# A change to a kernel

A Trainium2 kernel in raw Bass. Each change is traced through the code before it is run; then its result is given, and at the end why.

## The inputs

From the reference program:

~~~python
D_MODEL = 1024
BATCH = 1
SEQ = 256
DEPTH = 2
HGRN_HEADS = 4
HGRN_DIM = 128
HGRN_WIDTH = HGRN_HEADS * HGRN_DIM
RET_HEADS = 4
RET_DIM = 128
RET_WIDTH = RET_HEADS * RET_DIM
SWA_Q_HEADS = 8
SWA_KV_HEADS = 2
SWA_DIM = 64
SWA_Q_WIDTH = SWA_Q_HEADS * SWA_DIM
SWA_KV_WIDTH = SWA_KV_HEADS * SWA_DIM
WINDOW = 128
SWA_BLOCK = 128
N_BRANCHES = 3
CHUNK = 64
ROPE_THETA = 10000.0
N_MEM = 256
X_HEADS = 4
X_DIM = D_MODEL // X_HEADS
PEER_HEADS = 8
PEER_N_KEYS = 128
PEER_N_EXPERTS = PEER_N_KEYS * PEER_N_KEYS
PEER_TOPK = 16
PEER_QDIM = 256
PEER_HALF = PEER_QDIM // 2
PEER_TOK_BLOCK = 128
EPS = 1e-6
NEG_BIG = -1e30
TINY = 1e-30
IN_SIZES = (HGRN_WIDTH,) * 4 + (RET_WIDTH,) * 4 + (SWA_Q_WIDTH, SWA_KV_WIDTH, SWA_KV_WIDTH, N_BRANCHES * D_MODEL)
IN_COLS = int(sum(IN_SIZES))
IN_SPLITS = tuple(int(c) for c in np.cumsum(IN_SIZES)[:-1])
kernel_name = 'hybrid_hgrn2_retnet_swa_peer'
_drawn_inputs = setup_inputs
def setup_inputs(seed: int = 0) -> dict:
    key = jax.random.key(seed)
    ks = jax.random.split(key, 24)
    f32 = jnp.float32
    nrm = lambda k, shape, scale: jax.random.normal(k, shape, f32) * scale
    gain = lambda k, shape: 1.0 + 0.02 * jax.random.normal(k, shape, f32)
    offset = jax.random.randint(ks[2], (BATCH, 1), 0, 4096, dtype=jnp.int32)
    positions = offset + jnp.arange(SEQ, dtype=jnp.int32)[None, :]
    return {
        'x': nrm(ks[0], (BATCH, SEQ, D_MODEL), 1.0),
        'mem': nrm(ks[1], (BATCH, N_MEM, D_MODEL), 1.0),
        'positions': positions,
        'ln_mix': gain(ks[3], (DEPTH, D_MODEL)),
        'w_in': nrm(ks[4], (DEPTH, D_MODEL, IN_COLS), D_MODEL ** -0.5),
        'lb_param': nrm(ks[5], (DEPTH, HGRN_WIDTH), 1.0),
        'hgrn_norm': gain(ks[6], (DEPTH, HGRN_WIDTH)),
        'swa_sinks': nrm(ks[7], (DEPTH, SWA_Q_HEADS), 0.5),
        'w_br_hgrn': nrm(ks[8], (DEPTH, HGRN_WIDTH, D_MODEL), HGRN_WIDTH ** -0.5),
        'w_br_ret': nrm(ks[9], (DEPTH, RET_WIDTH, D_MODEL), RET_WIDTH ** -0.5),
        'w_br_swa': nrm(ks[10], (DEPTH, SWA_Q_WIDTH, D_MODEL), SWA_Q_WIDTH ** -0.5),
        'w_out': nrm(ks[11], (DEPTH, D_MODEL, D_MODEL), D_MODEL ** -0.5),
        'ln_xq': gain(ks[12], (DEPTH, D_MODEL)),
        'ln_xkv': gain(ks[13], (DEPTH, D_MODEL)),
        'w_xq': nrm(ks[14], (DEPTH, D_MODEL, D_MODEL), D_MODEL ** -0.5),
        'w_xk': nrm(ks[15], (DEPTH, D_MODEL, D_MODEL), D_MODEL ** -0.5),
        'w_xv': nrm(ks[16], (DEPTH, D_MODEL, D_MODEL), D_MODEL ** -0.5),
        'w_xo': nrm(ks[17], (DEPTH, D_MODEL, D_MODEL), D_MODEL ** -0.5),
        'ln_ffn': gain(ks[18], (DEPTH, D_MODEL)),
        'peer_wq': nrm(ks[19], (DEPTH, D_MODEL, PEER_HEADS * PEER_QDIM), D_MODEL ** -0.5),
        'peer_keys': nrm(ks[20], (DEPTH, 2, PEER_HEADS, PEER_N_KEYS, PEER_HALF), PEER_HALF ** -0.5),
        'peer_u': nrm(ks[21], (DEPTH, PEER_N_EXPERTS, D_MODEL), D_MODEL ** -0.5),
        'peer_v': nrm(ks[22], (DEPTH, PEER_N_EXPERTS, D_MODEL), PEER_HEADS ** -0.5),
        'ln_final': gain(ks[23], (D_MODEL,)),
    }
def setup_inputs(seed=0):
    import zlib
    import numpy as np
    out = dict(_drawn_inputs(seed))
    spreads = {}
    factors = {'swa_sinks': 4.165, 'ln_xq': 3.651, 'ln_xkv': 3.042, 'ln_final': 2.904}
    for name, (base, spread) in spreads.items():
        noise = np.random.default_rng([zlib.crc32(name.encode()), seed]).standard_normal(out[name].shape)
        drawn = base * np.exp(spread * noise) if base else spread * noise
        out[name] = jnp.asarray(drawn.astype(out[name].dtype))
    for name, factor in factors.items():
        out[name] = (out[name] * factor).astype(out[name].dtype)
    return out
~~~

## The kernel

This version passes the check below. Parts that the changes do not touch are left out, as marked.

~~~python
from contextlib import ExitStack
import numpy as np
import concourse.bass as bass
from concourse import mybir
ALU = mybir.AluOpType
ACT = mybir.ActivationFunctionType
AX = mybir.AxisListType
F32 = mybir.dt.float32
F32R = mybir.dt.float32r
BF16 = mybir.dt.bfloat16
I32 = mybir.dt.int32
U32 = mybir.dt.uint32
P = 128
D = 1024
KC = D // P
T = 256
NT = T // P
DEPTH = 2
# ... lines 19 to 21 left out
HEADS = 4
SWA_DIM = 64
N_MEM = 256
# ... lines 25 to 27 left out
NK = 128
SLOTS = 4
AHEAD = 96
BATCH = 4
# ... lines 32 to 44 left out
G_OUT, G_XK, G_XQ, G_XV, G_XO = 19, 21, 23, 25, 27
G_WQ = 29
G_AHEAD = 33
G_MAIN = G_AHEAD + AHEAD // SLOTS
N_MAIN = (NK - AHEAD) // 2
G_TAIL = G_MAIN + N_MAIN
N_TAIL = AHEAD // SLOTS
GROUPS = G_TAIL + N_TAIL
T_RQ, T_RV, T_RG, T_SQ, T_SKV, T_HF, T_HQ, T_HI, T_HG, T_GATE = 0, 8, 12, 16, 20, 24, 28, 32, 36, 40
T_LATE = 64
# ... lines 55 to 64 stand in the diff
    lin[-1] = 1
    ret = (10000.0 ** (-lin.astype(np.float64))).astype(f)
    swa = (10000.0 ** (-np.arange(0, SWA_DIM, 2) / SWA_DIM)).astype(f)
    freq = np.stack([np.tile(ret, 2), np.tile(swa, 4)], 1)
    def rotation(dim):
        r = np.zeros((P, P), f)
        for p in range(P):
            half = (p % dim) < dim // 2
# ... lines 73 to 95 left out
def build(nc, a):
    ctx = ExitStack()
    with ctx:
        def sb(name, shape, dt=F32):
            return ctx.enter_context(nc.sbuf_tensor(name, shape, dt))
        sems = {}
        def sem(name):
            if name not in sems:
                sems[name] = ctx.enter_context(nc.semaphore(name))
            return sems[name]
# ... lines 106 to 110 left out
        with nc.sbuf_tensor("o_r", [P, 6144], F32R) as o_r:
            pass
        o_f = sb("o_f", [P, 6144])
        freq = sb("freq", [P, 2])
        ident = sb("ident", [P, P])
        iota = sb("iota", [P, P], BF16)
        iota_f = sb("iota_f", [P, P])
        ones = sb("ones", [P, P])
        zeros = sb("zeros", [P, P], BF16)
        smalls = sb("smalls", [P, DEPTH, 44])
        small = sb("small", [P, 44])
        gains = {"mix": 0, "xq": 8, "xkv": 16, "ffn": 24}
        hgain = small[:, 32:36]
        sink = small[:, 36:44]
        lower_all = sb("lower_all", [P, DEPTH, HEADS])
# ... lines 126 to 132 stand in the diff
        mx = sb("mx", [P, 8])
        rsum = sb("rsum", [P, 8])
        esink = sb("esink", [P, 8])
        arena = sb("arena", [P, 27392])
        def part(at, *shape, dt=F32, of=arena):
            n = int(np.prod(shape)) // (2 if dt is BF16 else 1)
            v = of[:, at:at + n]
            if of is arena and dt is not F32:
                v = v.bitcast(dt)
            if len(shape) == 1:
                return v
            names = "abcd"[:len(shape)]
            return v.rearrange(f"p ({' '.join(names)}) -> p {' '.join(names)}",
                               **{k: n for k, n in zip(names, shape)})
# ... lines 147 to 179 left out
        left = part(0, 4 * T)
        right = part(1024, 4 * T)
# ... lines 182 to 194 stand in the diff
        actv = part(0, AHEAD, T)
        kscore = part(10240, 2, NT, SLOTS, NK)
# ... lines 197 to 215 left out
        y_rows = part(0, NT, D)
        product = part(24576, T)
        lbp = part(P, DEPTH, HEADS)
        branch_r = [part(0, 3, HEADS, T, of=o_r), part(3072, 3, HEADS, T, of=o_r)]
        mn_r = [part(0, KC, N_MEM, of=o_r), part(2048, KC, N_MEM, of=o_r)]
        xo_r = mn_r
        hr = [h_r[:, 0], h_r[:, 1]]
# ... lines 223 to 228 stand in the diff
            return bank[:, 4 + n % 2, 0:T]
# ... lines 230 to 236 left out
        def loaded(eng, g, s):
            eng.wait_ge(sem(f"slot{s}_loaded"), (g + 1) * 16)
        def used(eng, g, s):
            eng.wait_ge(sem(f"slot{s}_used"), g + 2)
# ... lines 241 to 248 stand in the diff
                             ).then_inc(sem(f"slot{s}_loaded"), 16)
            for s in range(SLOTS):
                load(0, s)
            def refill(g, s):
                sp.wait_ge(sem(f"low{s}"), g)
                load(g, s)
            with sp.Fori(0, DEPTH) as l:
                def gate_tile(j, parity):
                    sp.wait_ge(sem("multiplied"), l * NK + j * GB - GB)
                    sp.dma_start(gate_tiles[:, parity], a["gates"][:, :, bass.ds(j * GB, GB), :].rearrange("c p b t -> p c b t")
                                 ).then_inc(sem(f"gate{parity}_loaded"), 16)
# ... lines 260 to 264 left out
                for parity in range(2):
                    sp.wait_ge(sem(f"gates_kept{parity}"), l * 128 + 144)
# ... lines 267 to 287 left out
                refills(GROUPS - 3, (0, 1))
                gate_tile(NK // GB - 1, 1)
                refills(GROUPS - 3, (2, 3))
# ... lines 291 to 300 stand in the diff
                pool.wait_ge(sem(f"high{s}"), g + 1)
                pool.tensor_tensor(w_lo[:, s, :], ring[:, s, :], w_hi[:, s, :], ALU.subtract
                                   ).then_inc(sem(f"low{s}"), 1)
            for s in range(SLOTS):
                low_part(0, s)
            with pool.Fori(0, DEPTH) as l:
                with pool.Fori(1, G_AHEAD + PURE + 1) as g:
                    for s in range(SLOTS):
                        low_part(l * GROUPS + g, s)
                for s in range(SLOTS):
# ... lines 311 to 318 stand in the diff
            def rms_sums(src, chunks, ready, at, out):
                pe.wait_ge(ready, at)
# ... lines 321 to 333 stand in the diff
                def settle():
                    pe.sem_inc(sem("pe_settled"), 1)
                def wait_tile(g, s):
                    pe.wait_ge(sem(f"low{s}"), l * GROUPS + g + 1)
                def bank_free(n):
                    pe.wait_ge(sem("bank_free"), l * TILES + n + 1)
                def all_free(n):
                    pe.wait_ge(sem("bank_free"), l * TILES + n + 2)
# ... lines 342 to 347 left out
                def feature_tile(g, s, n, src, norm=None, pairs=None):
                    wait_tile(g, s)
                    bank_free(n)
                    for k in range(KC):
                        if norm is not None:
                            ev("h_ready", norm * KC + k + 1, 3 * KC)
                        if pairs and k % 2 == 0:
                            ev(pairs, k // 2 + 1, KC // 2)
                        m = product3(tile_out(s), weights(s, k), [v[:, k, :] for v in src], k == 0, k == KC - 1)
                    m.then_inc(sem(f"slot{s}_used"), 1)
                def token_pair(g, s, n, src):
                    wait_tile(g, s)
                    wait_tile(g, s + 1)
                    for t in range(NT):
# ... lines 362 to 366 left out
                        m.then_inc(sem("token_half") if t == 0 else sem(f"slot{s}_used"), 1)
# ... lines 368 to 370 left out
                def group(g, n, tile, src):
                    for s in range(SLOTS):
                        tile(g, s, n + s, src)
                def groups(g0, count, n0, tile, src):
# ... lines 375 to 381 stand in the diff
                ev("rope_tables", 32, 32)
                all_free(T_RV)
                for n, src in enumerate((rq, rk)):
# ... lines 385 to 399 left out
                pe.sem_inc(sem("slot3_used"), 1)
# ... lines 401 to 446 left out
                    m.then_inc(sem("win_summed"), 1)
# ... lines 448 to 456 stand in the diff
                for s in (0, 1):
                    feature_tile(G_GATE + 1, s, T_GATE + 4 + s, hr)
# ... lines 459 to 483 left out
                def branch_group(b):
                    all_free(T_BR[b])
                    ev("branch_low", (1, 3, 4)[b], 4)
                    for s in range(SLOTS):
# ... lines 488 to 493 left out
                        m.then_inc(sem(f"slot{s}_used"), 1)
# ... lines 495 to 500 left out
                rms_sums(span.rearrange("p (h t) -> p h t", h=HEADS), HEADS, sem("hgrn_squared"), l + 1, bank[:, 2, 0:T]
# ... lines 502 to 504 left out
                settle()
                with pe.Fori(0, 2) as i:
                    for s in range(SLOTS):
# ... lines 508 to 515 stand in the diff
                xs = four.rearrange("p b (c m) -> p (b c) m", c=2)
# ... lines 517 to 535 left out
                for k in range(KC):
# ... lines 537 to 540 left out
                                      start=(c == 0), stop=(c == 1))
# ... lines 542 to 548 stand in the diff
                                     start=False, stop=True, skip_group_check=True)
# ... lines 550 to 556 left out
                square_sum(KC - 1).then_inc(sem("summed"), 1)
                def key_scores(i, r):
                    pe.wait_ge(sem("bank_free"), l * TILES + T_WQ + (i * 2 + r + 1) * SLOTS + 2)
# ... lines 560 to 617 left out
                def down(g, s, n, parity):
                    wait_tile(g, s)
                    pe.wait_ge(sem("gated"), l * NK + n + 1)
                    for t in range(NT):
                        for u, v in ((0, 0), (1, 0), (0, 1)):
                            for half in range(2):
# ... lines 624 to 630 stand in the diff
                        up(G_MAIN + i, 2 * r, AHEAD + i * 2 + r, r)
                        down(G_MAIN + i, 2 * r + 1, i * 2 + r, r)
                settle()
                with pe.Fori(0, N_TAIL) as i:
                    for s in range(SLOTS):
# ... lines 636 to 663 stand in the diff
            act.sem_inc(sem("keys_read"), 2)
# ... lines 665 to 678 stand in the diff
                def copied(n):
                    act.wait_ge(sem("bank_free"), l * TILES + n + 2)
                def split_next(g, s):
                    used(act, l * GROUPS + g, s)
                    high_part(l * GROUPS + g + 1, s)
                def parts(src, dst, made, at, per, done):
                    ev(made, at, per)
                    act.activation(dst, src, ACT.Copy).then_inc(sem(done), 1)
# ... lines 687 to 699 stand in the diff
                                   ).then_inc(sem("bank_free"), 1)
                    high_part(l * GROUPS + g + 1, s)
                def evac_group(g, out, n0=0):
                    for s in range(SLOTS):
                        evac(g, s, out(n0 + s))
# ... lines 705 to 710 left out
                def by_feature(dst):
                    return lambda n: dst[:, bass.ds(n, 1), :]
                def evac_pair(g, s, pair, dst, cols=2 * P):
                    ev("token_half", pair + 1, PAIRS)
                    act.activation(dst(0), tile_out(0)[:, 0:cols], ACT.Copy).then_inc(sem("bank_free"), 1)
                    used(act, l * GROUPS + g, s)
                    act.activation(dst(1), tile_out(1)[:, 0:cols], ACT.Copy).then_inc(sem("bank_free"), 1)
                    act.sem_inc(sem(f"slot{s + 1}_used"), 1)
# ... lines 719 to 737 left out
                act.sem_inc(sem("bank_free"), 1)
# ... lines 739 to 743 left out
                act.activation(rrms, pview(0, 2, "p (h t) -> p h t", h=HEADS), ACT.Sqrt, bias=eps[:, :],
                               scale=1.0 / P).then_inc(sem("ret_rooted"), 1)
# ... lines 746 to 755 left out
                def window_turned(half):
                    ev("win_turned", half + 1, 2)
                    act.activation(wpt, bank[:, 0:4, 0:3 * P], ACT.Copy).then_inc(sem("win_turned_out"), 1)
                def window_out(half):
                    ev("win_summed", half + 1, 2)
                    p0 = half * SWA_DIM
# ... lines 762 to 767 stand in the diff
                def gate_out(q):
                    evac(G_GATE + q // SLOTS, q % SLOTS, gates[:, q:q + 1, :])
# ... lines 770 to 772 left out
                copied(T_HI)
# ... lines 774 to 779 stand in the diff
                ev("forget")
# ... lines 781 to 814 left out
                split_next(G_BR0, 1)
                gates_on(GATES_OF[2], SLOTS)
# ... lines 817 to 823 stand in the diff
                    evac(G_LATE, s, gates[:, GATES_OF[2] + SLOTS + s:GATES_OF[2] + SLOTS + s + 1, :])
# ... lines 825 to 830 left out
                parts(hgo, branch_r[0][:, 2, :, :], "hgrn_out", 1, 1, "branch_high")
                for s in range(1, SLOTS):
# ... lines 833 to 854 stand in the diff
                for c in range(8):
                    act.activation(xp[:, c, :], xs[:, c, :], ACT.Exp, bias=negm[:, c:c + 1],
                                   scale=(2 * P) ** -0.5, accum_out=rsum[:, c:c + 1]).then_inc(sem("x_exp"), 1)
# ... lines 858 to 863 left out
                for b in range(4):
                    parts(xs[:, 2 * b:2 * b + 2, :], xo_r[0][:, 2 * b:2 * b + 2, :], "x_summed", b + 1, 4, "xo_high")
# ... lines 866 to 874 stand in the diff
                    def scores_out(r):
                        act.wait_ge(sem("keys_scored"), l * 4 + i * 2 + r + 1)
                        act.wait_ge(sem("keys_read"), l * 4 + i * 2 + r + 1)
                        act.activation(kscore[:, r], bank[:, 2 * r:2 * r + 2, :].rearrange("p t (k n) -> p t k n", k=SLOTS),
                                       ACT.Copy).then_inc(sem("keys_out"), 1)
# ... lines 880 to 928 left out
                def gated_high(m, parity):
                    act.wait_ge(sem("multiplied"), l * NK + m + 1)
# ... lines 931 to 933 left out
                with act.Fori(0, N_MAIN) as i:
                    for r in range(2):
                        gated_high(i * 2 + r + 1, 1 - r)
                        gelu(G_MAIN + i, 2 * r, r, TURN + i * 2 + r)
                        split_next(G_MAIN + i, 2 * r + 1)
                def tail(i, last):
# ... lines 940 to 953 stand in the diff
            def link(ins):
# ... lines 955 to 966 stand in the diff
                link(dve.tensor_tensor(top, top, lbp[:, d, :], ALU.max))
            for d in range(DEPTH):
                link(dve.tensor_tensor(lower_all[:, d, :], lbp[:, d, :], top, ALU.subtract))
            dve.sem_inc(sem("lb_shifted"), 1)
# ... lines 971 to 977 left out
            link(dve.tensor_copy(lower_all[:, 0, :], lbp[:, 0, :]))
            for d in range(1, DEPTH):
# ... lines 980 to 987 stand in the diff
                dve.wait_ge(sem("inverted"), n + 1)
                for k in range(KC):
                    dve.scalar_tensor_tensor(h[:, k, :], x[:, k, :], gain[:, k:k + 1], rinv[:, :],
                                             ALU.mult, ALU.mult).then_inc(sem(done), 1)
# ... lines 992 to 995 left out
            with dve.Fori(0, DEPTH) as l:
                chained = [0]
                def link(ins):
                    chained[0] += 1
                    ins.then_inc(sem("chain"), 1)
                    dve.wait_ge(sem("chain"), l * CHAIN + chained[0])
                def ev(name, n=1, per=1):
                    dve.wait_ge(sem(name), l * per + n)
                def settle():
                    dve.sem_inc(sem("settled"), 1)
                def out_of_banks(n):
                    dve.wait_ge(sem("bank_free"), l * TILES + n + 2)
                def low_of(dst, src, hi, high, at, per, done):
                    ev(high, at, per)
                    dve.tensor_tensor(dst, src, hi, ALU.subtract).then_inc(sem(done), 1)
# ... lines 1011 to 1017 left out
                gain = {k: small[:, n:n + KC] for k, n in gains.items()}
# ... lines 1019 to 1061 left out
                dve.tensor_tensor(rrms, rrms, rgs, ALU.mult).then_inc(sem("ret_out"), 1)
# ... lines 1063 to 1100 left out
                dve.sem_inc(sem("level_ready"), 1)
# ... lines 1102 to 1118 left out
                    return dve.copy_predicated(st2, bc(bc(level_mask[:, i - 1, :], 1, 2), 1, HEADS), scored)
                def first_span():
# ... lines 1121 to 1126 stand in the diff
                for i, m in enumerate(LEVELS):
                    if i == 0:
# ... lines 1129 to 1136 left out
                    dve.sem_inc(sem("level_ready"), 1)
                    if i < 8:
                        c = halves(cum, m)
                        link(dve.tensor_tensor(c[:, :, 1, :], c[:, :, 1, :], bc(c[:, :, 0, m - 1], 2, m), ALU.add))
# ... lines 1141 to 1147 stand in the diff
                    ev("gates_ready", b + 1, 3)
                    for s in tiles:
# ... lines 1150 to 1156 stand in the diff
                            dve.tensor_tensor(g, y, g, ALU.mult).then_inc(sem("bank_free"), 1)
                            out_of_banks(T_BR[b] + s + 1)
                            if b == 2:
                                dve.wait_ge(sem("mixed_ready"), l * 2 * SLOTS + s + 1)
                            dve.tensor_tensor(o, o, g, ALU.add).then_inc(sem("mixed_ready"), 1)
# ... lines 1162 to 1166 left out
                for hd in range(HEADS):
                    ins = dve.tensor_scalar(hgs[:, hd, :], hgs[:, hd, :], hgain[:, hd:hd + 1], None, ALU.mult)
                link(ins)
# ... lines 1170 to 1175 stand in the diff
                gate_branch(1, (0,))
                low_of(branch_r[1][:, 2, :, :], hgo, branch_r[0][:, 2, :, :], "branch_high", 4, 4, "branch_low")
# ... lines 1178 to 1195 stand in the diff
                            used(dve, l * GROUPS + g0 + i, s)
# ... lines 1197 to 1203 stand in the diff
                dve.tensor_scalar(negm[:, :], mx[:, :], -(2 * P) ** -0.5, None, ALU.mult).then_inc(sem("x_max"), 1)
                ev("x_exp", 8, 8)
                link(dve.reciprocal(rsum[:, :], rsum[:, :]))
                dve.tensor_tensor(xp, xp, bc(rsum[:, :], 2, N_MEM), ALU.mult).then_inc(sem("x_probs"), 1)
# ... lines 1208 to 1261 left out
                def one_hots(j, parity):
# ... lines 1263 to 1265 left out
                    for t in range(BATCH):
                        at = bass.ds(j * BATCH + t, 1)
                        ins = dve.tensor_scalar(one2[:, parity, t, :], iota_f[:, :], selT[:, 1, at], selT[:, 2, at],
                                                ALU.is_equal, ALU.mult)
                    ins.then_inc(sem("hot_ready"), 1)
                def low_part(g, s):
                    dve.wait_ge(sem(f"high{s}"), l * GROUPS + g + 1)
                    dve.tensor_tensor(w_lo[:, s, :], ring[:, s, :], w_hi[:, s, :], ALU.subtract
                                      ).then_inc(sem(f"low{s}"), 1)
# ... lines 1275 to 1318 left out
                def tail(i, last):
                    for r in range(16):
                        s, g = r % 4, G_TAIL + i * 4 + r // 4
                        n = NK - AHEAD + i * 16 + r
                        if not (last and r == 15):
                            used(dve, l * GROUPS + g - (s == 0), (s - 1) % 4)
                            dve.wait_ge(sem("up_free"), l * NK + n + 4)
                            if r % 8 == 7:
                                dve.wait_ge(sem(f"gate{1 - r // 8}_loaded"), l * 128 + N_MAIN * 2 + i * 16 + 16 * (1 + r // 8))
# ... lines 1328 to 1334 left out
                    tail(i, False)
# ... lines 1336 to 1347 stand in the diff
           ln_xq, ln_xkv, w_xq, w_xk, w_xv, w_xo, ln_ffn, peer_wq, peer_keys, peer_u, peer_v, ln_final):
# ... lines 1349 to 1368 left out
        for g, part in ((G_RQ, rq), (G_RK, rk), (G_RV, rv), (G_RG, rg), (G_SQ, sq[:, pair]), (G_HF, hf), (G_HQ, hq),
                        (G_HI, hi), (G_HG, hg), (G_GATE, gl[:, :late]), (G_LATE, gl[:, late:]), (G_XK, w_xk[l]), (G_XV, w_xv[l]), (G_OUT, w_out[l]),
                        (G_XQ, w_xq[l]), (G_XO, w_xo[l]), (G_WQ, peer_wq[l])):
            put(g, tiles(np.asarray(part)))
        for s, part in enumerate((sv, sv, sk, sk)):
            put(G_SKV, tiles(part), s)
        for b, part in enumerate((w_br_ret[l], np.asarray(w_br_swa[l])[pair], w_br_hgrn[l])):
# ... lines 1376 to 1386 left out
    small = np.concatenate(
# ... lines 1388 to 1409 left out
~~~

## The check

Each version is built for the chip and then run in the instruction-level simulator with its race detector on. The run must end, and the outputs must be finite and agree with the reference within bounds. A version can fail by a data race, a semaphore race, a deadlock, NaN or inf, wrong values, a read of memory that it has not written, or a refusal by the build. The simulator fills memory that was never written with NaN and refuses most reads of bytes that still belong to an earlier tile. The race detector takes semaphore waits and drains, with what follows from them, as order. Queue order serves between TensorE's matmuls and transposes, except in the row-tile case below; on another engine it does not order a compute instruction's write after an earlier compute instruction's read, whatever the distance. It also counts as data races, when nothing orders them, two engines on one PSUM bank and 32-partition quadrant, reads included; two matmuls from different row tiles of one tiling mode into one bank and quadrant; and two Pool instructions in which different Q7 cores both read or both write the same 16 partitions, the cores being counted from each operand's start partition. A wait on an engine's compute instruction covers its earlier compute instructions. Most reads of SBUF or PSUM bytes last written under another tensor's name are refused, padding included.

## Change 1, to the kernel above

~~~diff
--- before.py
+++ after.py
@@ -55,10 +55,10 @@
 T_BR = (60, 68, 72)
 T_OUT, T_XK, T_XQ, T_XV, T_XO, T_WQ, TILES = 76, 84, 92, 100, 108, 116, 132
 P_RV, P_SV, P_HI, P_XV, PAIRS = 0, 2, 3, 5, 9
-SQUARES = KC // 2 + 1 + KC
+SQUARES = KC + KC + KC // 2
 GATES_OF = (0, KC, 2 * KC)
 LEVELS = (0, 1, 2, 4, 8, 16, 32, 64, 128)
-CHAIN = 145
+CHAIN = 146
 def lay_constants():
     f = np.float32
     lin = np.arange(64, dtype=f) * (f(1) / f(63))
@@ -126,7 +126,8 @@
         low = sb("low", [P, HEADS])
         oml = sb("oml", [P, HEADS])
         gfin = sb("gfin", [P, KC])
-        eps = sb("eps", [P, 1])
+        eps_pair = sb("eps", [P, 2])
+        eps, spare = eps_pair[:, 0:1], eps_pair[:, 1:2]
         rinv = sb("rinv", [P, T])
         minv = sb("minv", [P, N_MEM])
         negm = sb("negm", [P, 8])
@@ -182,13 +183,12 @@
         span = part(2048, 4 * T)
         small_f = part(8704, 4 * T)
         hgo = part(2048, HEADS, T)
-        mixed = part(0, KC, T)
         square = part(14592, KC, T)
         h = part(16640, KC, T)
         xq = part(0, KC, T)
         xp = part(2048, 8, N_MEM)
         xpt = part(4096, XH, 2, T)
-        mem = part(7680, KC, N_MEM)
+        mem = part(24832, KC, N_MEM)
         kT = part(11776, KC, N_MEM)
         xv = part(18688, NT, D)
         keys = part(20736, 2 * PH, NK)
@@ -223,6 +223,8 @@
         gated_r = [part(0, 2, T, of=o_r), part(512, 2, T, of=o_r)]
         bank = ctx.enter_context(nc.psum_tensor("banks", [P, 8, 512], F32))
         four = bank[:, 0:4, :]
+        mixed_2 = part(1024, 2, T)
+        mixed = [mixed_2 if s == 2 else bank[:, s, :].rearrange("p (c t) -> p c t", c=2) for s in range(SLOTS)]
         def pview(b, banks, pattern, **k):
             return bank[:, b:b + banks, :].rearrange("p b n -> p (b n)").rearrange(pattern, **k)
         def tile_out(n):
@@ -241,8 +243,11 @@
         block = ctx.enter_context(nc.Block())
         @block.sync
         def _(sp):
-            for dst, src in ((x[:, :, :], a["x"]), (mem, a["mem"]), (smalls[:, :, :], a["small"]),
-                             (lbp, a["lb"]), (gfin[:, :], a["gfin"]), (freq[:, :], a["c_freq"]), (ident[:, :], a["c_ident"]), (iota_f[:, :], a["c_iota"])):
+            sp.dma_start(lbp, a["lb"]).then_inc(sem("lb_loaded"), 16)
+            for k in range(0, KC, 2):
+                sp.dma_start(x[:, k:k + 2, :], a["x"][:, k:k + 2, :]).then_inc(sem(f"x{k}_loaded"), 16)
+            for dst, src in ((smalls[:, :, :], a["small"]), (freq[:, :], a["c_freq"]), (ident[:, :], a["c_ident"]),
+                             (iota_f[:, :], a["c_iota"]), (gfin[:, :], a["gfin"])):
                 sp.dma_start(dst, src).then_inc(sem("consts"), 16)
             def load(g, s):
                 sp.dma_start(ring[:, s, :], a["stream"][bass.ds(g * SLOTS + s, 1)].rearrange("a p n -> (a p) n")
@@ -291,10 +296,11 @@
                 refills(GROUPS - 2)
                 refills(GROUPS - 1)
                 refills(GROUPS)
-            sp.wait_ge(sem("final"), KC)
-            sp.dma_start(a["out"], h).then_inc(sem("stored"), 16)
-            sp.wait_ge(sem("stored"), 16)
-        N_CONST = 8 * 16
+            for k in range(0, KC, 2):
+                sp.wait_ge(sem("final"), k + 2)
+                sp.dma_start(a["out"][:, k:k + 2, :], h[:, k:k + 2, :]).then_inc(sem("stored"), 16)
+            sp.wait_ge(sem("stored"), KC // 2 * 16)
+        N_CONST = 5 * 16
         @block.gpsimd
         def _(pool):
             def low_part(g, s):
@@ -311,8 +317,7 @@
                     low_part(l * GROUPS + GROUPS, s)
         @block.tensor
         def _(pe):
-            pe.wait_ge(sem("consts"), N_CONST)
-            pe.wait_ge(sem("setup_dve"), 2)
+            pe.wait_ge(sem("setup_dve"), 1)
             pe.sem_inc(sem("spread"), 2)
             for s in range(SLOTS):
                 pe.sem_inc(sem(f"slot{s}_used"), 1)
@@ -321,13 +326,14 @@
                 for k in range(chunks):
                     m = pe.matmul(out, ones[:, :], src[:, k, :], start=(k == 0), stop=(k == chunks - 1))
                 return m
-            rms_sums(square, KC, sem("mem_squared"), 1, bank[:, 6, 0:T]).then_inc(sem("mem_summed"), 1)
             def rms_pairs(at):
                 for k in range(KC):
                     if k % 2 == 0:
                         pe.wait_ge(sem("squared"), at + k // 2 + 1)
                     m = pe.matmul(bank[:, 6, 0:T], ones[:, :], square[:, k, :], start=(k == 0), stop=(k == KC - 1))
                 m.then_inc(sem("summed"), 1)
+            rms_pairs(0)
+            pe.wait_ge(sem("consts"), N_CONST)
             with pe.Fori(0, DEPTH) as l:
                 def ev(name, n=1, per=1):
                     pe.wait_ge(sem(name), l * per + n)
@@ -375,7 +381,7 @@
                     settle()
                     with pe.Fori(0, count) as i:
                         group(g0 + i, n0 + i * SLOTS, tile, src)
-                rms_pairs(l * SQUARES)
+                settle()
                 with pe.Fori(0, 2) as i:
                     for s in range(SLOTS):
                         feature_tile(G_RQ + i, s, T_RQ + i * SLOTS + s, hr, 0 if s == 0 else None)
@@ -448,9 +454,11 @@
                 ev("ret_rooted")
                 window_scores(0)
                 token_group(G_HI, T_HI, hr)
+                ev("ret_out")
+                rms_sums(square, KC, sem("mem_squared"), l + 1, bank[:, 6, 0:T]).then_inc(sem("mem_summed"), 1)
                 window_turn(0)
                 group(G_HG, T_HG, feature_tile, hr)
-                ev("ret_out")
+                ev("mem_rooted")
                 window_values(0)
                 window_scores(1)
                 group(G_GATE, T_GATE, feature_tile, hr)
@@ -508,8 +516,11 @@
                         feature_tile(G_OUT + i, s, T_OUT + i * SLOTS + s, hr, pairs=None if s else "mixed_low")
                 all_free(T_XK)
                 ev("mn_low", KC, KC)
-                group(G_XK, T_XK, feature_tile, mn_r)
-                rms_sums(square, KC, sem("squared"), l * SQUARES + 5, bank[:, 6, 0:T]).then_inc(sem("summed"), 1)
+                for s in range(SLOTS):
+                    if s == 2:
+                        rms_sums(square, KC, sem("squared"), l * SQUARES + KC // 2 + KC, bank[:, 6, 0:T]
+                                 ).then_inc(sem("summed"), 1)
+                    feature_tile(G_XK, s, T_XK + s, mn_r)
                 group(G_XK + 1, T_XK + 4, feature_tile, mn_r)
                 ev("h_ready", 2 * KC, 3 * KC)
                 groups(G_XQ, 2, T_XQ, feature_tile, hr)
@@ -542,7 +553,7 @@
                     if k % 2:
                         m.then_inc(sem("x_summed"), 1)
                 def square_sum(k):
-                    pe.wait_ge(sem("squared"), l * SQUARES + 5 + k + 1)
+                    pe.wait_ge(sem("squared"), l * SQUARES + KC // 2 + KC + k + 1)
                     return pe.matmul(bank[:, 6, 0:T], ones[:, :],
                                      square[:, k, :] if isinstance(k, int) else
                                      square[:, bass.ds(k, 1), :].rearrange("p a t -> p (a t)"),
@@ -624,7 +635,7 @@
                                 m = pe.matmul(bank[:, 2 * t + half, :], gated_r[v][:, parity, t * P:(t + 1) * P],
                                               (w_hi, w_lo)[u][:, s, half * 512:(half + 1) * 512],
                                               start=False, stop=True, skip_group_check=True)
-                    m.then_inc(sem(f"slot{s}_used"), 1)
+                        m.then_inc(sem(f"slot{s}_used") if t else sem("down_half"), 1)
                 settle()
                 with pe.Fori(0, N_MAIN) as i:
                     for r in range(2):
@@ -636,28 +647,25 @@
                         down(G_TAIL + i, s, NK - AHEAD + i * SLOTS + s, s % 2)
                 pe.wait_ge(sem("up_free"), l * NK + NK + 2)
                 for t in range(NT):
-                    ev(f"y_out{t}")
                     for k in range(KC):
+                        if k % 4 == 0:
+                            ev(f"y_out{t}{k // 4}")
                         m = pe.transpose(bank[:, 4 + k // 2, (k % 2) * T + t * P:(k % 2) * T + (t + 1) * P],
                                          y_rows[:, t, k * P:(k + 1) * P], ident[:, :])
                         if t and k % 2:
                             m.then_inc(sem("y_turned"), 1)
-            rms_pairs(DEPTH * SQUARES)
+                rms_pairs(l * SQUARES + KC // 2 + 2 * KC)
         @block.scalar
         def _(act):
             def high_part(g, s):
                 loaded(act, g, s)
                 act.activation(w_hi[:, s, :], ring[:, s, :], ACT.Copy).then_inc(sem(f"high{s}"), 1)
-            act.wait_ge(sem("consts"), N_CONST)
-            act.wait_ge(sem("setup_dve"), 2)
-            act.activation(square, mem, ACT.Square).then_inc(sem("mem_squared"), 1)
-            for s in range(SLOTS):
-                high_part(0, s)
-            act.wait_ge(sem("mem_summed"), 1)
-            act.activation(minv[:, :], bank[:, 6, 0:T], ACT.Sqrt, bias=eps[:, :], scale=1.0 / D
-                           ).then_inc(sem("mem_rooted"), 1)
             act.wait_ge(sem("lb_shifted"), 1)
             act.activation(lbp, lower_all[:, :, :], ACT.Exp).then_inc(sem("lb_exp"), 1)
+            act.activation(spare[:, :], eps[:, :], ACT.Sqrt)
+            for k in range(0, KC, 2):
+                act.wait_ge(sem(f"x{k}_loaded"), 16)
+                act.activation(square[:, k:k + 2, :], x[:, k:k + 2, :], ACT.Square).then_inc(sem("squared"), 1)
             act.sem_inc(sem("bank_free"), 2)
             act.sem_inc(sem("up_free"), 2)
             act.sem_inc(sem("keys_out"), 2)
@@ -665,14 +673,12 @@
             act.sem_inc(sem("spread_free"), 2)
             for parity in range(2):
                 act.sem_inc(sem(f"gates_kept{parity}"), 16)
-            def root(n):
-                for k in range(0, KC, 2):
-                    act.activation(square[:, k:k + 2, :], x[:, k:k + 2, :], ACT.Square).then_inc(sem("squared"), 1)
-                take_root(n)
             def take_root(n):
                 act.wait_ge(sem("summed"), n + 1)
                 act.activation(rinv[:, :], bank[:, 6, 0:T], ACT.Sqrt, bias=eps[:, :], scale=1.0 / D
                                ).then_inc(sem("rooted"), 1)
+            take_root(0)
+            high_part(0, 0)
             with act.Fori(0, DEPTH) as l:
                 def ev(name, n=1, per=1):
                     act.wait_ge(sem(name), l * per + n)
@@ -687,13 +693,15 @@
                 def high_parts(n):
                     for k in range(KC):
                         parts(h[:, k, :], hr[0][:, k, :], "h_made", n * KC + k + 1, 3 * KC, "h_high")
-                ev("x_ready", 1, 3)
                 for dst, src in ((posi, a["pos"].partition_broadcast(P).rearrange("p a t -> p (a t)")), (rot, a["c_rot"])):
                     act.dma_start(dst, src).then_inc(sem("rope_tables"), 16)
+                for k in range(KC):
+                    parts(h[:, k, :], hr[0][:, k, :], "h_made", k + 1, 3 * KC, "h_high")
+                    if k in (1, 4, 7):
+                        split_next(-1, (1, 4, 7).index(k) + 1)
                 for dst, src in ((decay, a["c_decay"]), (level_mask, a["c_level"]), (window, a["c_window"])):
                     act.dma_start(dst, src).then_inc(sem("tables"), 16)
-                root(l * 3)
-                high_parts(0)
+                act.dma_start(mem, a["mem"]).then_inc(sem("mem_loaded"), 16)
                 def evac(g, s, dst):
                     used(act, l * GROUPS + g, s)
                     act.activation(dst, tile_out(s).rearrange("p (a t) -> p a t", a=dst.shape[1]), ACT.Copy
@@ -762,6 +770,8 @@
                     act.activation(branch_r[0][p0:p0 + SWA_DIM, 1, :, :],
                                    pview(6, 2, "p (h t) -> p h t", h=4)[p0:p0 + SWA_DIM], ACT.Copy
                                    ).then_inc(sem("branch_high"), 1)
+                ev("mem_loaded", 16, 16)
+                act.activation(square, mem, ACT.Square).then_inc(sem("mem_squared"), 1)
                 parts(rrms, branch_r[0][:, 0, :, :], "ret_out", 1, 1, "branch_high")
                 def hi_out(s):
                     evac_pair(G_HI, s, P_HI + s // 2, lambda t: hi[:, t, s * P:(s + 2) * P])
@@ -774,6 +784,9 @@
                 for n, (dst, src, scale) in enumerate(((cum, hf, 1.0), (kin, hf, -1.0), (qin, hq, 1.0))):
                     act.activation(dst, src.rearrange("p h t -> p (h t)"), ACT.Sigmoid, scale=scale
                                    ).then_inc(sem("hgrn_sig"), 1)
+                ev("mem_summed")
+                act.activation(minv[:, :], bank[:, 6, 0:T], ACT.Sqrt, bias=eps[:, :], scale=1.0 / D
+                               ).then_inc(sem("mem_rooted"), 1)
                 window_turned(0)
                 evac_group(G_HG, by_feature(hg))
                 window_out(0)
@@ -817,7 +830,6 @@
                 split_next(G_BR0, 2)
                 split_next(G_BR0, 3)
                 ev("hgrn_summed")
-                act.dma_start(mem, a["mem"]).then_inc(sem("mem_loaded"), 16)
                 act.activation(span.rearrange("p (h t) -> p h t", h=HEADS), ro, ACT.Square
                                ).then_inc(sem("hgrn_squared"), 1)
                 for s in range(SLOTS):
@@ -833,22 +845,31 @@
                     split_next(G_BR1, s)
                 for s in range(SLOTS):
                     split_next(G_BR2, s)
-                    parts(mixed[:, 2 * s:2 * s + 2, :], hr[0][:, 2 * s:2 * s + 2, :], "mixed_ready", SLOTS + s + 1,
+                    parts(mixed[s], hr[0][:, 2 * s:2 * s + 2, :], "mixed_ready", SLOTS + s + 1,
                           2 * SLOTS, "mixed_high")
+                def square_of(k, n):
+                    act.wait_ge(sem("bank_free"), l * TILES + n + k + 3)
+                    act.activation(square[:, k, :], x[:, k, :], ACT.Square).then_inc(sem("squared"), 1)
                 for k in range(KC):
+                    if k < SLOTS:
+                        for c in (2 * k, 2 * k + 1):
+                            parts(mem[:, c, :], mn_r[0][:, c, :], "mn_made", c + 1, KC, "mn_high")
                     split_next(G_OUT + k // SLOTS, k % SLOTS)
-                    parts(mem[:, k, :], mn_r[0][:, k, :], "mn_made", k + 1, KC, "mn_high")
-                ev("x_ready", 2, 3)
-                act.activation(square, x[:, :, :], ACT.Square).then_inc(sem("squared"), 1)
-                evac_group(G_XK, by_feature(kT))
-                act.wait_ge(sem("summed"), l * 3 + 2)
-                act.activation(rinv[:, :], bank[:, 6, 0:T], ACT.Sqrt, bias=eps[:, :], scale=1.0 / D
-                               ).then_inc(sem("rooted"), 1)
+                    square_of(k, T_OUT)
+                evac(G_XK, 0, by_feature(kT)(0))
+                evac(G_XK, 1, by_feature(kT)(1))
+                take_root(l * 3 + 1)
+                evac(G_XK, 2, by_feature(kT)(2))
                 for k in range(KC):
                     parts(h[:, k, :], hr[0][:, k, :], "h_made", KC + k + 1, 3 * KC, "h_high")
+                    if k == 2:
+                        evac(G_XK, 3, by_feature(kT)(3))
+                    if k == 5:
+                        evac(G_XK + 1, 0, by_feature(kT)(4))
                 act.dma_start(keys, a["keys"][bass.ds(l, 1)].rearrange("a p g n -> (a p) g n")
                               ).then_inc(sem("keys_loaded"), 16)
-                evac_group(G_XK + 1, by_feature(kT), 4)
+                for s in range(1, SLOTS):
+                    evac(G_XK + 1, s, by_feature(kT)(SLOTS + s))
                 evac_groups(G_XQ, 2, by_feature(xq))
                 ev("x_max")
                 xs = four.rearrange("p b (c m) -> p (b c) m", c=2)
@@ -866,9 +887,7 @@
                 for i in range(2):
                     for s in range(SLOTS):
                         split_next(G_XO + i, s)
-                        act.wait_ge(sem("bank_free"), l * TILES + T_XO + i * SLOTS + s + 3)
-                        act.activation(square[:, i * SLOTS + s, :], x[:, i * SLOTS + s, :], ACT.Square
-                                       ).then_inc(sem("squared"), 1)
+                        square_of(i * SLOTS + s, T_XO)
                 take_root(l * 3 + 2)
                 high_parts(2)
                 with act.Fori(0, 2) as i:
@@ -940,14 +959,27 @@
                     for s in range(SLOTS):
                         if not (last and s == SLOTS - 1):
                             gated_high(NK - AHEAD + i * SLOTS + s + 1, (s + 1) % 2)
-                        split_next(G_TAIL + i, s)
+                        if not last:
+                            split_next(G_TAIL + i, s)
                 with act.Fori(0, N_TAIL - 1) as i:
                     tail(i, False)
                 tail(N_TAIL - 1, True)
-                act.activation(y_rows[:, 0, :], bank[:, 0:2, :].rearrange("p b n -> p (b n)"), ACT.Copy
-                               ).then_inc(sem("y_out0"), 1)
-            act.wait_ge(sem("x_ready"), DEPTH * 3 + 1)
-            root(DEPTH * 3)
+                act.activation(spare[:, :], eps[:, :], ACT.Sqrt)
+                def y_out(t, half):
+                    act.activation(y_rows[:, t, half * 512:(half + 1) * 512], bank[:, 2 * t + half, :], ACT.Copy
+                                   ).then_inc(sem(f"y_out{t}{half}"), 1)
+                ev("down_half", NK, NK)
+                y_out(0, 0)
+                y_out(0, 1)
+                split_next(GROUPS - 1, 0)
+                for s in range(1, SLOTS):
+                    used(act, l * GROUPS + GROUPS - 1, s)
+                y_out(1, 1)
+                for b in range(4):
+                    ev("x_added", b + 1, 4)
+                    act.activation(square[:, 2 * b:2 * b + 2, :], x[:, 2 * b:2 * b + 2, :], ACT.Square
+                                   ).then_inc(sem("squared"), 1)
+                take_root(l * 3 + 3)
         @block.vector
         def _(dve):
             chained = [0]
@@ -955,12 +987,10 @@
                 chained[0] += 1
                 ins.then_inc(sem("setup_chain"), 1)
                 dve.wait_ge(sem("setup_chain"), chained[0])
-            dve.sem_inc(sem("x_ready"), 1)
             dve.memset(eps[:, :], EPS)
             dve.memset(zeros[:, :], 0.0)
             dve.memset(ones[:, :], 1.0).then_inc(sem("setup_dve"), 1)
-            dve.wait_ge(sem("consts"), N_CONST)
-            dve.tensor_copy(iota[:, :], iota_f[:, :]).then_inc(sem("setup_dve"), 1)
+            dve.wait_ge(sem("lb_loaded"), 16)
             top = low[:, :]
             link(dve.tensor_copy(top, lbp[:, 0, :]))
             for d in range(1, DEPTH):
@@ -980,8 +1010,8 @@
                 link(dve.tensor_tensor(lower_all[:, d, :], lower_all[:, d - 1, :], lbp[:, d, :], ALU.add))
             for d in range(DEPTH):
                 link(dve.tensor_tensor(lower_all[:, d, :], lower_all[:, d, :], lbp[:, 0, :], ALU.subtract))
-            dve.wait_ge(sem("mem_rooted"), 1)
-            link(dve.reciprocal(minv[:, :], minv[:, :]))
+            dve.wait_ge(sem("consts"), N_CONST)
+            link(dve.tensor_copy(iota[:, :], iota_f[:, :]))
             def scaled(n, gain, done, then=None):
                 dve.wait_ge(sem("rooted"), n + 1)
                 dve.reciprocal(rinv[:, :], rinv[:, :]).then_inc(sem("inverted"), 1)
@@ -1121,6 +1151,8 @@
                     window_low(0)
                     log_sums()
                     span_of(1)
+                ev("mem_rooted")
+                link(dve.reciprocal(minv[:, :], minv[:, :]))
                 window_softmax(1, first_span)
                 window_low(1)
                 link(take_level(0))
@@ -1141,7 +1173,7 @@
                         span_of(2 * m)
                 dve.sem_inc(sem("hgrn_scores"), 1)
                 def low_mixed(s):
-                    low_of(hr[1][:, 2 * s:2 * s + 2, :], mixed[:, 2 * s:2 * s + 2, :], hr[0][:, 2 * s:2 * s + 2, :],
+                    low_of(hr[1][:, 2 * s:2 * s + 2, :], mixed[s], hr[0][:, 2 * s:2 * s + 2, :],
                            "mixed_high", s + 1, SLOTS, "mixed_low")
                 def gate_branch(b, tiles=range(SLOTS)):
                     g0 = GATES_OF[b]
@@ -1150,7 +1182,7 @@
                         used(dve, l * GROUPS + G_BR[b], s)
                         y = bank[:, 4 + s % 2, :].rearrange("p (j t) -> p j t", j=2)
                         g = gates[:, g0 + 2 * s:g0 + 2 * s + 2, :]
-                        o = mixed[:, 2 * s:2 * s + 2, :]
+                        o = mixed[s]
                         if b == 0:
                             dve.tensor_tensor(o, y, g, ALU.mult).then_inc(sem("bank_free"), 1)
                         else:
@@ -1170,6 +1202,9 @@
                 ev("hgrn_squared")
                 summed = pview(6, 2, "p (h t) -> p h t", h=HEADS)
                 link(dve.tensor_tensor(summed, summed, hgs, ALU.mult))
+                for k in range(KC):
+                    dve.scalar_tensor_tensor(mem[:, k, :], mem[:, k, :], gain["xkv"][:, k:k + 1], minv[:, :],
+                                             ALU.mult, ALU.mult).then_inc(sem("mn_made"), 1)
                 ev("hgrn_rooted")
                 link(dve.reciprocal(rinv[:, :], rinv[:, :]))
                 dve.tensor_tensor(hgo, summed, bc(rinv[:, :], 1, HEADS), ALU.mult).then_inc(sem("hgrn_out"), 1)
@@ -1178,18 +1213,14 @@
                 gate_branch(1, (1, 2, 3))
                 gate_branch(2)
                 low_mixed(SLOTS - 1)
-                ev("mem_loaded", 16, 16)
                 settle()
                 for k in range(KC):
-                    dve.scalar_tensor_tensor(mem[:, k, :], mem[:, k, :], gain["xkv"][:, k:k + 1], minv[:, :],
-                                             ALU.mult, ALU.mult).then_inc(sem("mn_made"), 1)
+                    if k < SLOTS:
+                        for c in (2 * k, 2 * k + 1):
+                            low_of(mn_r[1][:, c, :], mem[:, c, :], mn_r[0][:, c, :], "mn_high", c + 1, KC, "mn_low")
                     used(dve, l * GROUPS + G_OUT + k // SLOTS, k % SLOTS)
                     dve.tensor_tensor(x[:, k, :], x[:, k, :], tile_out(k), ALU.add).then_inc(sem("bank_free"), 1)
-                    if k:
-                        low_of(mn_r[1][:, k - 1, :], mem[:, k - 1, :], mn_r[0][:, k - 1, :], "mn_high", k, KC, "mn_low")
                 out_of_banks(T_OUT + 2 * SLOTS)
-                dve.sem_inc(sem("x_ready"), 1)
-                low_of(mn_r[1][:, KC - 1, :], mem[:, KC - 1, :], mn_r[0][:, KC - 1, :], "mn_high", KC, KC, "mn_low")
                 def add_tiles(g0, n0):
                     with dve.Fori(0, 2) as i:
                         for s in range(SLOTS):
@@ -1197,7 +1228,6 @@
                             o = x[:, bass.ds(i * SLOTS + s, 1), :].rearrange("p a t -> p (a t)")
                             dve.tensor_tensor(o, o, tile_out(s), ALU.add).then_inc(sem("bank_free"), 1)
                     out_of_banks(n0 + 2 * SLOTS)
-                    dve.sem_inc(sem("x_ready"), 1)
                 normalised(1, gain["xq"])
                 ev("x_scored")
                 link(dve.tensor_reduce(mx[:, :], four.rearrange("p b (c m) -> p (b c) m", c=2), AX.X, ALU.max))
@@ -1336,12 +1366,13 @@
                 tail(N_TAIL // 4 - 1, True)
                 for s in range(SLOTS):
                     used(dve, l * GROUPS + GROUPS - 1, s)
-                dve.tensor_copy(y_rows[:, 1, :], bank[:, 2:4, :].rearrange("p b n -> p (b n)")).then_inc(sem("y_out1"), 1)
+                dve.tensor_copy(y_rows[:, 1, 0:512], bank[:, 2, :]).then_inc(sem("y_out10"), 1)
                 for b in range(4):
                     ev("y_turned", b + 1, 4)
                     o = x[:, 2 * b:2 * b + 2, :]
-                    ins = dve.tensor_tensor(o, o, bank[:, 4 + b, :].rearrange("p (c t) -> p c t", c=2), ALU.add)
-                ins.then_inc(sem("x_ready"), 1)
+                    dve.tensor_tensor(o, o, bank[:, 4 + b, :].rearrange("p (c t) -> p c t", c=2), ALU.add
+                                      ).then_inc(sem("x_added"), 1)
+                ev("x_added", 4, 4)
                 assert chained[0] == CHAIN, chained[0]
             scaled(DEPTH * 3, gfin, "final")
 def kernel(x, mem, positions, ln_mix, w_in, lb_param, hgrn_norm, swa_sinks, w_br_hgrn, w_br_ret, w_br_swa, w_out,
~~~

### Trace

1. Hunks in order.
 - `SQUARES` becomes 8+8+4 = 20 and `CHAIN` 146.
 - `eps` becomes column 0 of a `[P, 2]` tensor, with `spare` as column 1.
 - `mixed` becomes PSUM banks 0, 1, 3 plus SBUF `mixed_2` at 1024..1535; `mem` moves to 24832..26879.
 - SP: `lb_loaded`, `x{k}_loaded`, five `consts`; the output leaves in four DMAs.
 - PE: waits `setup_dve` 1, then `rms_pairs(0)`; the memory sum moves into the loop; the XK square sum sits at s == 2; `down_half`; four `y_out` semaphores; `rms_pairs` at the loop's end.
 - ACT: start reordered, `mem` loaded and squared in the loop, per-chunk squares, new tail.
 - DVE: `setup_dve` once, `minv` reciprocal in the loop, `mn_made` earlier, `x_added`.

2. Counting `squared`. Before the loop ACT posts 4. One layer posts 8 at T_OUT, 8 at T_XO and 4 at the tail, which is 20 = `SQUARES`. The XK sum waits l*20 + 4 + 8 = 12: initial 4 plus 8. `square_sum(k)` waits 12+k+1, and the tail `rms_pairs(l*20+20)` waits 21..24, against 4+8+8+4 = 24. For l = 1 the first wait is 32 = 24+8. All agree.

3. Counting `summed` and `rooted`. The initial `rms_pairs(0)` gives 1; each layer adds XK, XO and tail, three more. `take_root(0)` waits 1, `take_root(l*3+1)` 2, `l*3+2` 3, `l*3+3` 4. DVE's final `scaled(DEPTH*3)` waits `rooted` 7, and 1+6 = 7 are posted.

4. `setup_dve` is now incremented once, by the ones memset; PE waits 1. ACT has no `setup_dve` wait. It reads `eps` after `lb_shifted` 1, which DVE posts after the memsets and several `link` waits. A wait on an engine's compute instruction covers its earlier compute instructions, and the chain waits made DVE see them complete; `lb_shifted` is therefore behind the eps memset. `act.activation(spare, eps, Sqrt)` writes column 1 only, which nobody reads, and eps has been written. The two writes of `spare` are both ACT, in the prologue and tail; write after write on ACT with many waits between. In the tail the previous write is ordered: PE's sum through `take_root` waits on `squared`, whose increments come from later ACT instructions.

5. CHAIN. Removed links in the loop: none seen. Added: `link(dve.reciprocal(minv...))`, one. 145+1 = 146. The setup chain loses that reciprocal and gains the iota copy; it has no constant. The iota copy is after `consts` 80, five DMAs of 16.

6. Who waits on x now? DVE's first access to x is in `normalised(0)`, behind `rooted` 1, behind `summed`, behind PE's `squared` waits, behind ACT's x waits. `lbp` is at 128 in the arena; DVE waits `lb_loaded` 16. `smalls`, `freq`, `ident`: PE waits `consts` before the loop, DVE before it too. ACT has no `consts` wait left: does ACT read `freq`, `smalls` or `sink`? `small` is evidently made by DVE from `smalls`; ACT's use of `sink`, if any, lies in left-out lines and would come after DVE-produced scores.

7. Arena overlap of `square` (14592..16639) with the new memory square. `act.activation(square, mem, Square)` follows `mem_loaded` and comes after the second-half `window_out` definition, before `parts(rrms, ...)`. PE sums it after `ev("ret_out")` and `mem_squared` l+1. The previous reader of square is PE's `rms_pairs`, which ACT knows complete from `take_root`. What else lives in 14592..16639 or 24832..26879 then? Those parts are in left-out lines; the old code squared only before the loop, and `decay`, `level_mask`, `rot` and others are unprinted. `product` is 24576..24831, so `mem` at 24832 begins exactly at its end, and 26880 is under 27392.

8. `mem` in layer 1: `act.dma_start(mem)` follows `high_parts`-like splitting at the layer's start. Among the earlier readers of the 24832 range are `low_of(mn_r[1])` on DVE and ACT `parts`, in layer 0. ACT's own `parts` are long followed by waits; DVE's reads precede `mn_low`, then XK, which ACT waits on through `slot_used`. That is ordered. Residents of the range late in a layer would be unprinted.

9. `mem_rooted`. PE: `rms_sums(..., bank[:, 6, 0:T])` after `ev("ret_out")`, which orders it after ACT's read of banks 0..1 and DVE's `rrms`. Then `window_turn(0)`, HG group, `ev("mem_rooted")`, then `window_values(0)` writes banks 6..7. Who accessed bank 6 before? `window_scores(0)` is before and its banks are left out, but the old code's `ev("ret_out")` stood before `window_values`, showing bank 6 to be the `window_values` target. ACT reads bank 6 after `mem_summed` l+1. Does a deadlock arise? ACT, before `mem_summed`, must do HI evacuation, sigmoids; PE, before posting, needs HI group, `ret_out`, and `mem_squared`. ACT posts `mem_squared` before `parts(rrms, ..."ret_out")`. HG needs banks freed by the HI evacuation, which ACT does earlier. DVE's `ev("mem_rooted")` comes before `window_softmax(1)`, and after the `window_softmax(0)` neighbourhood; ACT posts it before `window_turned(0)`, which needs DVE's first softmax, already done. `ACT` sigmoid needs no later DVE. No cycle.

10. `mixed` in PSUM banks 0, 1, 3; slot 2 in SBUF 1024..1535. Branch tiles use banks 4 and 5; `summed` uses 6..7. Yet the HGRN `rms_sums(span..., bank[:, 2, 0:T])` uses bank 2, which explains the SBUF slot. For `o = bank, y = bank, g` in b = 0: `tensor_tensor(o, y, g)` has one PSUM input. For b > 0: `g = y*g`, then `o = o + g` with one PSUM input. `low_of` has PSUM `mixed[s]` and SBUF `hr`: one PSUM input. Output is fp32, legal. ACT's `parts(mixed[s])` reads PSUM.

11. When are banks 0, 1, 3 taken by others? Gate branch 0 runs during or after HGRN. The PE writes HGRN level scores in banks unprinted; `gate_branch(0)` lies in left-out or partially shown lines around `G_BR0`. `hgrn_squared` with `summed` at 6..7 and its `rms_sums` in bank 2 suggest that by then banks 0, 1, 3 are idle. ACT and DVE collision: ACT reads bank s after `mixed_ready` SLOTS+s+1; DVE's next touch of the bank is `low_mixed(s)`, after `mixed_high`. Other banks differ. Does `mixed_2` at 1024..1535 collide? It lies inside the old `mixed` 0..2047 at exactly the old slot 2 place.

12. `bank 0..3` afterwards: the next writer is `tile_out(n)` at 4..5, and the attention scores use `four`, behind `h_ready`, which follows DVE's lows in order and `rooted`. Closed.

13. Is `square_of` safe? It waits `bank_free` l*132+76+k+3; DVE's add of tile k makes l*132+2+76+k+1. Match. It writes `square[:, k]` at 14592.. in SBUF; an earlier reader, the mem sum, was seen complete by `mem_summed`. Bank 6 XK sum: prior DVE access to bank 6 is `hgo`, followed by `branch_low` 4, which PE's branch 2 waits on. ACT order: evac 0 and 1, `take_root`, evac 2; PE: tiles 0, 1, sum, tile 2 needing tile 0's `bank_free`. No cycle.

14. MN: DVE makes `mn_made` after `ev("hgrn_squared")`; `mem` write follows ACT's Square read, closed through `mem_rooted`. ACT `parts` at k < 4 write `mn_r[0]` at o_r 0..2047, overlapping `branch_r[0]` 0..3071; readers include PE's branch matmuls, and ACT has seen `mixed_ready` for branch 2. `mn_r[1]` 2048..4095 overlaps both branch tensors, DVE having seen all `used`. Closed.

15. The `mn_high` order: DVE k = 0 waits `mn_high` 1, 2 before the OUT add; ACT posts them before `split_next`, which waits slot used from PE. No cycle.

16. Slot accounting at start: ACT `high_part(0, 0)` then `split_next(-1, 1..3)` with g = -1: `used` waits l*GROUPS - 1 + 2 = 1, PE's initial increment meeting it at l = 0; `high_part(l*GROUPS)`. For l = 1 slots 1..3 of the next group are split here, and the tail's `split_next(GROUPS-1, 0)` does slot 0. In `tail`, last skips its four, whose group is GROUPS-1. Exact. Pool's `low_part(l*GROUPS+GROUPS)` waits `high` in order s = 0..3, but slot 1 comes in the next layer; SP's refills of GROUPS wait `low`, already posted for earlier groups. After the last layer slots 1..3 are never split: does anything wait? Pool's line `low_part(l * GROUPS + GROUPS, s)` waits `high{s}` ≥ DEPTH*GROUPS+1 for s = 1, 2, 3, while ACT's highest for these is `high_part(DEPTH*GROUPS-1)`, giving only DEPTH*GROUPS. The printed lines `for s in range(SLOTS):` then omitted lines 311 onwards "stand in the diff", and the context shows `low_part(l * GROUPS + GROUPS, s)` unchanged inside the layer loop.

17. Which enclosing loop does that line have? The page prints `for s in range(SLOTS):` after the g loop and, as context, `low_part(l * GROUPS + GROUPS, s)` at its indentation, unconditional. At l = 1 it needs `high1` ≥ 2*GROUPS+1. ACT's posts on slot 1: prologue previously `high_part(0, s)`; now `split_next(-1, 1)` at l = 0 (index 0) and l = 1 (index GROUPS), plus groups 1..GROUPS-1 in each layer: 2*GROUPS in all. Does DVE's `low_part` or any unprinted ACT line after the loop supply it? The ACT section ends at `take_root(l * 3 + 3)` and the vector block follows at once. Nothing does.

18. Forecast: everything else closes, but in the last layer Pool waits on `high1` for a value one above the total number of splits. It would stop in `low_part(2*GROUPS, 1)` and the block would never finish, on every schedule. PSUM `mixed` and the moved `mem` are possible races, in unprinted lines, and rank below this.

Verdict before the run: it deadlocks (chance of passing: 7 in 100).

### Result

The version failed with a data race.

~~~text
PsumBankConflict: PSUM bank conflict (core 0): PE WRITE(banks) and the earlier DVE READ(banks) both use PSUM bank 6, partitions 0-31, and nothing orders them: the earlier instruction is DVE instruction #1335 and engine PE is only synchronized with DVE instructions through #1333.
Prior Instruction I-13849 : DVE TensorTensor wait:S[y_turned]>=R[DVE_tmp_9290] out=[dt.float32@x_set+1024:[[2048, 128], [1, 512]]] in=[dt.float32@x_set+1024:[[2048, 128], [1, 512]], dt.float32@banks_set+3072:[[4096, 128], [1, 512]]] op=AluOpType.add  update:S[x_added]++1
Current Instruction I-6881 :  PE Matmult wait:S[squared]>=R[PE_tmp_6878] out=[dt.float32@banks_set+3072:[[4096, 128], [1, 256]]] in=[dt.float32@arena_set+14592:[[27392, 128], [1, 256]], dt.float32@ones_set:[[128, 128], [1, 128]]] start_tensor_calc=True stop_tensor_calc=False tile_size=(128, 128) tile_position=(0, 0) 
~~~

## Trying a fix

The DVE `TensorTensor` is the tail add with b = 2: `x_set+1024` is chunk 4 and `banks_set+3072` is bank 6. The PE matmul is the first of the tail's `rms_pairs`, which writes bank 6. Its `squared` wait rests on the first tail Square, which waits only for `x_added` 1, the add with b = 0. That matches #1333 against #1335. The change set this off by squaring pairs as they arrive. PE must see `x_added` 3 before bank 6 is overwritten; waiting there keeps ACT's squares early. Steps 16 and 17 also hold: Pool's last `low_part` calls need `high1` to `high3` at 2*GROUPS + 1, but ACT posts 2*GROUPS. ACT therefore owes three splits after its loop, whose slots its tail has already seen `used`.

~~~diff
--- before.py
+++ after.py
@@ -655,4 +655,5 @@
                         if t and k % 2:
                             m.then_inc(sem("y_turned"), 1)
+                ev("x_added", 3, 4)
                 rms_pairs(l * SQUARES + KC // 2 + 2 * KC)
         @block.scalar
@@ -981,4 +982,6 @@
                                    ).then_inc(sem("squared"), 1)
                 take_root(l * 3 + 3)
+            for s in range(1, SLOTS):
+                high_part(DEPTH * GROUPS, s)
         @block.vector
         def _(dve):
~~~

The PE wait covers DVE's reads of banks 4 to 6, and DVE needs nothing from the sum before posting `x_added`, so no cycle arises. The three extra splits use the ring load that `refills(GROUPS)` already makes, and raise `high1` to `high3` to the count Pool requires. No chain link or other count changes. The remaining risk is a second race in layer 1, where moved `mem` and the memory squares may meet residents in lines left out. Chance of passing: 77 in 100.

The patched version passed the check.

The run confirms that the wait on `x_added` 3 orders bank 6. It was not run on a chip. The patch cures the race and gives up only the sum's start before the third add; the fourth can still overlap. Summing in bank 4, with `take_root` reading it there, would need no such wait. No run tested either hunk alone, so the hang is not proven. The three added splits feed only Pool's last parts, which no matmul reads.

## Why change 1 failed

The deciding rule, from the checker and the Trainium skill's PSUM page: two engines on one bank and quadrant must be ordered, reads included. Before the change, ACT waited for `x_ready`, posted on the last add, before it called `root`. A run on a chip could go wrong too: that page measured TensorE-write against VectorE-read collisions raising an error and mostly corrupting reads. This timing was not run on a chip.

The trace in hindsight. No step visited the tail's banks. Step 2 counted the tail's `rms_pairs(l*20+20)` and step 3 counted `summed`, but neither asked which bank the sum writes or who still reads it. Steps 9 and 13 checked bank 6 only for the memory and XK sums, so step 18's "everything else closes" was untested, and it is false. Neither race that step 18 listed, over `mixed` or `mem`, is the one reported.

The hang of steps 16 to 18 fits the printed lines, but no run showed it. It could bite only at the last layer's end, whereas the race already stands in the first layer's tail, so ranking it first was wrong. The patched version supplies the missing splits, so its pass does not show that the hang was real.

To carry over. When a whole-tensor wait is split into per-chunk increments, take the first chunk's wait and list which later chunks' reads it leaves unordered, by PSUM bank, against the consumer's first write.
